# A change to a kernel

A Trainium2 kernel in Tile for eight cores. Each change is traced through the code before it is run; then its result is given, and at the end why.

## The inputs

From the reference program:

~~~python
D_MODEL = 1024
BATCH = 1
SEQ = 512
DEPTH = 1
CHUNK = 64
N_META = 16
LEAD_PAD = CHUNK - N_META
A_HEADS = 16
A_KV_HEADS = 4
A_GROUP = A_HEADS // A_KV_HEADS
A_HEAD_DIM = 64
WINDOW = 128
WINDOW_CHUNKS = WINDOW // CHUNK
G_HEADS = 8
G_DK = 128
G_DV = 128
CONV_K = 4
FFN_HIDDEN = -(-8 * D_MODEL // (3 * 256)) * 256
ALPHA = (2 * DEPTH) ** 0.25
BETA_INIT = (8 * DEPTH) ** -0.25
A_Q = A_HEADS * A_HEAD_DIM
A_KV = A_KV_HEADS * A_HEAD_DIM
G_QK = G_HEADS * G_DK
G_VW = G_HEADS * G_DV
SPLITS = (A_Q, A_KV, A_KV, G_QK, G_QK, G_VW, G_VW, G_HEADS, G_HEADS, D_MODEL, D_MODEL)
SPLIT_IDX = [int(i) for i in np.cumsum(SPLITS)[:-1]]
PROJ_WIDTH = int(sum(SPLITS))
CONV_CH = 2 * G_QK + G_VW
kernel_name = "hybrid_swa_sink_gdn_gated_merge_deepnorm"
_drawn_inputs = setup_float32
def setup_float32(seed: int = 0) -> dict:
    key = jax.random.key(0)
    ks = jax.random.split(key, 24)
    f32 = jnp.float32
    def nrm(k, shape, scale):
        return jax.random.normal(k, shape, f32) * scale
    dt = jnp.exp(jax.random.uniform(ks[9], (DEPTH, G_HEADS), f32, math.log(1e-3), math.log(1e-1)))
    return {
        'x': nrm(ks[0], (BATCH, SEQ, D_MODEL), 1.0),
        'meta': nrm(ks[1], (N_META, D_MODEL), 1.0),
        'ln_in_g': 1.0 + nrm(ks[2], (D_MODEL,), 0.02),
        'ln_in_b': nrm(ks[3], (D_MODEL,), 0.02),
        'w_in': nrm(ks[4], (DEPTH, D_MODEL, PROJ_WIDTH), D_MODEL ** -0.5),
        'b_in': nrm(ks[5], (DEPTH, PROJ_WIDTH), 0.02),
        'attn_sinks': nrm(ks[6], (DEPTH, A_HEADS), 1.0),
        'conv_w': nrm(ks[7], (DEPTH, CONV_K, CONV_CH), CONV_K ** -0.5),
        'a_log': jnp.log(jax.random.uniform(ks[8], (DEPTH, G_HEADS), f32, 1.0, 16.0)),
        'dt_bias': dt + jnp.log(-jnp.expm1(-dt)),
        'gdn_norm_g': 1.0 + nrm(ks[10], (DEPTH, G_DV), 0.02),
        'w_branch_a': nrm(ks[11], (DEPTH, A_Q, D_MODEL), BETA_INIT * A_Q ** -0.5),
        'w_branch_b': nrm(ks[12], (DEPTH, G_VW, D_MODEL), BETA_INIT * G_VW ** -0.5),
        'w_out': nrm(ks[13], (DEPTH, D_MODEL, D_MODEL), BETA_INIT * D_MODEL ** -0.5),
        'b_out': nrm(ks[14], (DEPTH, D_MODEL), 0.02),
        'ln1_g': 1.0 + nrm(ks[15], (DEPTH, D_MODEL), 0.02),
        'ln1_b': nrm(ks[16], (DEPTH, D_MODEL), 0.02),
        'w_ffn_in': nrm(ks[17], (DEPTH, D_MODEL, 2 * FFN_HIDDEN), D_MODEL ** -0.5),
        'w_ffn_out': nrm(ks[18], (DEPTH, FFN_HIDDEN, D_MODEL), BETA_INIT * FFN_HIDDEN ** -0.5),
        'ln2_g': 1.0 + nrm(ks[19], (DEPTH, D_MODEL), 0.02),
        'ln2_b': nrm(ks[20], (DEPTH, D_MODEL), 0.02),
    }
def setup_float32(seed=0):
    import zlib
    import numpy as np
    out = dict(_drawn_inputs(seed))
    spreads = {}
    factors = {'meta': 4.492,
     'ln_in_b': 2.799,
     'b_in': 8.0,
     'attn_sinks': 200.0,
     'gdn_norm_g': 27.684,
     'b_out': 3.285,
     'ln1_g': 2.746,
     'ln1_b': 2.758,
     'ln2_g': 22.744,
     'ln2_b': 23.696,
     'w_branch_a': 5.884}
    for name, (base, spread) in spreads.items():
        noise = np.random.default_rng([zlib.crc32(name.encode()), seed]).standard_normal(out[name].shape)
        drawn = base * np.exp(spread * noise) if base else spread * noise
        out[name] = __import__('jax').numpy.asarray(drawn.astype(out[name].dtype))
    for name, factor in factors.items():
        out[name] = (out[name] * factor).astype(out[name].dtype)
    return out
def setup_inputs():
    return {k: jnp.asarray(v).astype(jnp.bfloat16) for k, v in setup_float32(0).items()}
~~~

## The kernel

This version passes the check below. Parts that the changes do not touch are left out, as marked.

~~~python
from concourse import mybir
import concourse.bass as bass
BF = mybir.dt.bfloat16
F32 = mybir.dt.float32
AF = mybir.ActivationFunctionType
ALU = mybir.AluOpType
AX = mybir.AxisListType
GROUPS = [list(range(8))]
ALL = ("core_a", "core_b", "hbm")
ALPHA = 2.0 ** 0.25
NEG = -30000.0
TMP2K = {"x0", "x1", "x2", "x3", "xm", "xn", "tg", "ho", "h1", "tgf", "sgf", "y", "Pn", "PT", "wakd", "tz", "w_k", "w_v", "w_q", "w_z", "w_aq", "w_ga", "w_gb"}
BIG = {"w_branch_a", "w_branch_b", "w_out", "part", "prc", "fin"}
TMP1K = {"kTb", "vTb", "qTb", "kTth", "vTth", "qTth", "sqk", "sqq", "zs", "xo", "ma", "mb", "mg", "res", "rs2", "h1b", "yb_", "h1s", "ybs", "ybr", "P1", "P1T"}
ROT = {"Y": 4, "TT": 6, "Tn": 4}
def input_shard_spec():
    return {"w_ffn_out": (None, ALL, None)}
def kernel(tc, ins, outs):
    nc = tc.nc
    out = outs[0]
    pid = nc.partition_id()
    w_in, b_in = ins["w_in"], ins["b_in"]
    with tc.sbuf_pool(name="sb", bufs=1) as sb, tc.psum_pool(name="ps", bufs=8) as ps:
        uid = [0]
        def T(shape, dt=BF, name=None):
            uid[0] += 1
            if name in TMP2K:
                return sb.tile(shape, dt, name=f"{name}_{uid[0]}", tag="tmp2k", bufs=17)
            if name in TMP1K:
                return sb.tile(shape, dt, name=f"{name}_{uid[0]}", tag="tmp1k", bufs=12)
            if name in BIG:
                return sb.tile(shape, dt, name=f"{name}_{uid[0]}", tag="big16k", bufs=3)
            if name in ROT:
                return sb.tile(shape, dt, name=f"{name}_{uid[0]}", tag=name, bufs=ROT[name])
            return sb.tile(shape, dt, name=f"{name or 't'}_{uid[0]}")
        def P(dt=F32, name="p"):
            uid[0] += 1
            return ps.tile([128, 512 if dt == F32 else 1024], dt, name=f"{name}_{uid[0]}", tag="bank")
        V, S, G, PE = nc.vector, nc.scalar, nc.gpsimd, nc.tensor
        def mm(o, l, r, start=True, stop=True, **kw):
            return PE.matmul(o, l, r, start=start, stop=stop, **kw)
        S.preload_act_table_set("natural_log_exp_and_others")
        xt = [T([128, 1024], name=f"x{t}") for t in range(4)]
        xm = T([16, 1024], name="xm")
        for t in range(4):
            (nc.sync if t % 2 == 0 else nc.scalar).dma_start(out=xt[t][:], in_=ins["x"][0, t * 128:(t + 1) * 128, :])
        nc.sync.dma_start(out=xm[:], in_=ins["meta"][:, :])
        rows = T([48, 128], name="rows")
        G.dma_start(out=rows[0:8, :], in_=ins["ln_in_g"].rearrange("(k p) -> k p", p=128))
        G.dma_start(out=rows[8:16, :], in_=ins["ln_in_b"].rearrange("(k p) -> k p", p=128))
        G.dma_start(out=rows[16:20, :], in_=b_in[0, 1536:1536 + 4096].rearrange("(k c) -> k c", c=1024)[:, bass.ds(pid * 128, 128)])
        G.dma_start(out=rows[20:22, :], in_=b_in[0, 5648:5648 + 2048].rearrange("(k c) -> k c", c=1024)[:, bass.ds(pid * 128, 128)])
        G.dma_start(out=rows[22:23, :], in_=b_in[0:1, bass.ds(pid * 128, 128)])
        kv = pid // 2
        G.dma_start(out=rows[23:24, 0:64], in_=b_in[0:1, bass.ds(kv * 64 + 1024, 64)])
        G.dma_start(out=rows[23:24, 64:128], in_=b_in[0:1, bass.ds(kv * 64 + 1024, 64)])
        G.dma_start(out=rows[24:36, :], in_=ins["conv_w"][0].rearrange("j (k c) -> j k c", c=1024)[:, :, bass.ds(pid * 128, 128)])
        G.dma_start(out=rows[36:37, :], in_=ins["gdn_norm_g"][0:1, :])
        r1 = T([1, 512], name="r1")
        G.dma_start(out=r1[:, 0:1], in_=b_in[0:1, bass.ds(pid + 5632, 1)])
        G.dma_start(out=r1[:, 1:2], in_=b_in[0:1, bass.ds(pid + 5640, 1)])
        G.dma_start(out=r1[:, 2:3], in_=ins["dt_bias"][0:1, bass.ds(pid, 1)])
        G.dma_start(out=r1[:, 64:128], in_=b_in[0:1, bass.ds(kv * 64 + 1280, 64)])
        G.dma_start(out=r1[:, 128:256], in_=b_in[0:1, bass.ds(pid * 128 + 4608, 128)])
        alog = T([128, 1], name="alog")
        G.dma_start(out=alog[:], in_=ins["a_log"][0:1, bass.ds(pid, 1)].to_broadcast([128, 1]))
        snk = T([128, 1], name="snk")
        for hh in range(2):
            G.dma_start(out=snk[hh * 64:(hh + 1) * 64, :], in_=ins["attn_sinks"][0:1, bass.ds(pid * 2 + hh, 1)].to_broadcast([64, 1]))
        wab = T([128, 8, 2], name="wab")
        def wload(eng, col0, width=128, mult=None, name="w"):
            t_ = T([128, 8, width], name=name)
            off = (pid * 128 if mult is None else mult) + col0
            eng.dma_start(out=t_[:], in_=w_in[0, :, bass.ds(off, width)].rearrange("(k p) c -> p k c", p=128))
            return t_
        with nc.allow_non_contiguous_dma(reason="two columns"):
            nc.scalar.dma_start(out=wab[:, :, 0:1], in_=w_in[0, :, bass.ds(pid + 5632, 1)].rearrange("(k p) c -> p k c", p=128))
            nc.scalar.dma_start(out=wab[:, :, 1:2], in_=w_in[0, :, bass.ds(pid + 5640, 1)].rearrange("(k p) c -> p k c", p=128))
        w_k = wload(nc.sync, 2560, name="w_k")
        w_v = wload(nc.scalar, 3584, name="w_v")
        w_q = wload(nc.sync, 1536, name="w_q")
        w_z = wload(nc.scalar, 4608, name="w_z")
        w_aq = wload(nc.sync, 0, name="w_aq")
        w_ak = wload(nc.scalar, 1024, 64, kv * 64, name="w_ak")
        w_av = wload(nc.sync, 1280, 64, kv * 64, name="w_av")
        w_ga = wload(nc.scalar, 5648, name="w_ga")
        w_gb = wload(nc.sync, 6672, name="w_gb")
        xo = T([128, 512], name="xo")
        for hf in range(2):
            nc.scalar.dma_start(out=xo[hf * 64:(hf + 1) * 64, :], in_=ins["x"][0, bass.ds(pid * 64, 64), hf * 512:(hf + 1) * 512])
        def bload(eng, ap1, name):
            t_ = T([128, 512], name=name)
            for hf in range(2):
                eng.dma_start(out=t_[hf * 64:(hf + 1) * 64, :], in_=ap1[0:1, hf * 512:(hf + 1) * 512].to_broadcast([64, 512]))
            return t_
        lig = bload(nc.sync, ins["ln_in_g"][:].unsqueeze(0), "lig")
        lib = bload(nc.scalar, ins["ln_in_b"][:].unsqueeze(0), "lib")
        bo = bload(nc.sync, ins["b_out"], "bo")
        def wfull(eng, name):
            t_ = T([128, 8, 1024], name=name)
            for k in range(0, 8, 2):
                eng.dma_start(out=t_[:, k:k + 2, :], in_=ins[name][0, k * 128:(k + 2) * 128, :].rearrange("(k p) c -> p k c", p=128))
            return t_
        Wa = wfull(nc.sync, "w_branch_a")
        Wb = wfull(nc.scalar, "w_branch_b")
        Wo = wfull(nc.sync, "w_out")
        l1g = bload(nc.scalar, ins["ln1_g"], "l1g")
        l1b = bload(nc.scalar, ins["ln1_b"], "l1b")
        wfg = T([128, 8, 352], name="wfg")
        wfu = T([128, 8, 352], name="wfu")
        for k in range(0, 8, 4):
            nc.sync.dma_start(out=wfg[:, k:k + 4, :], in_=ins["w_ffn_in"][0, k * 128:(k + 4) * 128, bass.ds(pid * 352, 352)].rearrange("(k p) c -> p k c", p=128))
            nc.scalar.dma_start(out=wfu[:, k:k + 4, :], in_=ins["w_ffn_in"][0, k * 128:(k + 4) * 128, bass.ds(pid * 352 + 2816, 352)].rearrange("(k p) c -> p k c", p=128))
        wfo = T([128, 3, 1024], name="wfo")
        nc.sync.dma_start(out=wfo[:, 0:2, :], in_=ins["w_ffn_out"][0, 0:256, :].rearrange("(k p) c -> p k c", p=128))
        nc.scalar.dma_start(out=wfo[0:96, 2, :], in_=ins["w_ffn_out"][0, 256:352, :])
        l2g = bload(nc.scalar, ins["ln2_g"], "l2g")
        l2b = bload(nc.scalar, ins["ln2_b"], "l2b")
        onesf = T([128, 128], F32, "onesf")
        V.memset(onesf[:], 1.0)
        onesb = T([128, 128], BF, "onesb")
        V.memset(onesb[:], 1.0)
        zerob = T([128, 128], BF, "zerob")
        V.memset(zerob[:], 0.0)
        mhalf = T([128, 16], F32, "mhalf")
        V.memset(mhalf[:], -0.5)
        ident = T([128, 128], BF, "ident")
        G.affine_select(ident[:], onesb[:], pattern=[[-1, 128]], compare_op=ALU.is_equal, fill=0.0, base=0, channel_multiplier=1)
        U = T([128, 128], F32, "U")
        G.affine_select(U[:], onesf[:], pattern=[[1, 128]], compare_op=ALU.is_ge, fill=0.0, base=0, channel_multiplier=-1)
        SL = T([128, 128], F32, "SL")
        G.affine_select(SL[:], onesf[:], pattern=[[-1, 128]], compare_op=ALU.is_gt, fill=0.0, base=0, channel_multiplier=1)
        NGs = T([128, 128], BF, "NGs")
        G.affine_select(NGs[:], zerob[:], pattern=[[-1, 128]], compare_op=ALU.is_gt, fill=NEG, base=0, channel_multiplier=1)
        NGi = T([128, 128], BF, "NGi")
        G.affine_select(NGi[:], zerob[:], pattern=[[1, 128]], compare_op=ALU.is_ge, fill=NEG, base=0, channel_multiplier=-1)
        def blockdiag(b, name):
            t_ = T([128, 128], BF, name)
            n = 128 // b
            G.affine_select(t_[:].rearrange("p (a b) -> p a b", b=b), onesb[:].rearrange("p (a b) -> p a b", b=b),
                            pattern=[[-b, n], [0, b]], compare_op=ALU.is_ge, fill=0.0, base=0, channel_multiplier=1)
            G.affine_select(t_[:].rearrange("p (a b) -> p a b", b=b), t_[:].rearrange("p (a b) -> p a b", b=b),
                            pattern=[[b, n], [0, b]], compare_op=ALU.is_ge, fill=0.0, base=b - 1, channel_multiplier=-1)
            return t_
        bd = {b: blockdiag(b, f"bd{b}") for b in (8, 16, 32, 64)}
        bd[128] = onesb
        off = {}
        for b in (8, 16, 32, 64):
            off[b] = T([128, 128], BF, f"off{b}")
            V.tensor_tensor(off[b][:], bd[2 * b][:], bd[b][:], ALU.subtract)
        pairf = T([128, 128], F32, "pairf")
        V.memset(pairf[:], 0.5)
        pv = pairf[:].rearrange("p (h t) -> p h t", h=2)
        pair2 = T([128, 128], F32, "pair2")
        G.affine_select(pair2[:].rearrange("p (h t) -> p h t", h=2), pv, pattern=[[-64, 2], [-1, 64]], compare_op=ALU.is_equal, fill=0.0, base=0, channel_multiplier=1)
        pair3 = T([128, 128], F32, "pair3")
        G.affine_select(pair3[:].rearrange("p (h t) -> p h t", h=2), pv, pattern=[[64, 2], [-1, 64]], compare_op=ALU.is_equal, fill=0.0, base=-64, channel_multiplier=1)
        pair = T([128, 128], F32, "pair")
        V.tensor_tensor(pair[:], pair2[:], pair3[:], ALU.add)
        b16 = bd[16]
        sel = T([128, 4, 64], BF, "sel")
        V.memset(sel[:], 0.0)
        amod = T([128, 16], BF, "amod")
        V.tensor_reduce(amod[:], ident[:].rearrange("p (r a) -> p a r", a=16), axis=AX.X, op=ALU.max)
        for i in range(4):
            V.tensor_copy(sel[:, i, i * 16:(i + 1) * 16], amod[:])
        cmask = T([128, 8], BF, "cmask")
        V.tensor_copy(cmask[:], b16[:].rearrange("p (c m) -> p c m", m=16)[:, :, 0])
        negrow = T([1, 64], BF, "negrow")
        V.memset(negrow[:], NEG)
        pr = P(BF)
        PE.transpose(pr[:, 0:37], rows[0:37, :], ident[0:37, 0:37])
        cols = T([128, 37], F32, "cols")
        V.tensor_copy(cols[:], pr[:, 0:37])
        lg, lb = cols[:, 0:8], cols[:, 8:16]
        hb = T([128, 8], F32, "hb")
        V.tensor_scalar(hb[:, 0:2], cols[:, 20:22], 0.5, None, ALU.mult)
        V.tensor_scalar(hb[:, 2:3], cols[:, 22:23], 0.125, None, ALU.mult)
        dg = T([128, 12, 128], BF, "dg")
        for j in range(12):
            V.tensor_scalar(dg[:, j, :], ident[:], cols[:, 24 + j:25 + j], None, ALU.mult)
        hT = T([128, 8, 528], name="hT")
        def rstd_of(var, n, eps, rows_=128):
            ve = T([128, n], F32, "ve")
            V.tensor_scalar(ve[0:rows_, :], var, eps, None, ALU.add)
            r_ = T([128, n], F32, "rs")
            G.tensor_tensor(r_[0:rows_, :], ve[0:rows_, :], mhalf[0:rows_, 0:n], ALU.pow)
            return r_
        xn = []
        for t in range(5):
            src = xt[t] if t < 4 else xm
            R = 128 if t < 4 else 16
            st = T([128, 2, 6], F32, "st")
            for hf in range(2):
                V.bn_stats(st[0:R, hf, :], src[0:R, hf * 512:(hf + 1) * 512])
            mv = T([128, 2], F32, "mv")
            V.bn_aggr(mv[0:R, :], st[0:R, :, :])
            rs = rstd_of(mv[0:R, 1:2], 1, 1e-5, R)
            xn_ = T([128, 1024], BF, "xn")
            V.tensor_scalar(xn_[0:R, :], src[0:R, :], mv[0:R, 0:1], rs[0:R, :], ALU.subtract, ALU.mult)
            xn.append(xn_)
        for kp in range(4):
            pt = P(BF, "ptx")
            for kk in range(2):
                k = kp * 2 + kk
                for t in range(4):
                    PE.transpose(pt[:, kk * 512 + t * 128:kk * 512 + (t + 1) * 128], xn[t][:, k * 128:(k + 1) * 128], ident[:])
            for kk in range(2):
                k = kp * 2 + kk
                if kk == 0:
                    S.activation(hT[:, k, 16:528], pt[:, kk * 512:(kk + 1) * 512], AF.Identity, bias=lb[:, k:k + 1], scale=lg[:, k:k + 1])
                else:
                    V.tensor_scalar(hT[:, k, 16:528], pt[:, kk * 512:(kk + 1) * 512], lg[:, k:k + 1], lb[:, k:k + 1], ALU.mult, ALU.add)
        ptm = P(BF, "ptm")
        for k in range(8):
            PE.transpose(ptm[:, k * 16:(k + 1) * 16], xn[4][0:16, k * 128:(k + 1) * 128], ident[0:16, 0:16])
        tm_ = T([128, 8, 16], F32, "tm_")
        V.tensor_tensor(tm_[:], ptm[:, 0:128].rearrange("p (k m) -> p k m", m=16), lg.unsqueeze(2).to_broadcast([128, 8, 16]), ALU.mult)
        V.tensor_tensor(hT[:, :, 0:16], tm_[:], lb.unsqueeze(2).to_broadcast([128, 8, 16]), ALU.add)
        hmr = T([128, 8, 128], name="hmr")
        V.tensor_copy(hmr[:].rearrange("p k (r m) -> p k r m", m=16), hT[:, :, 0:16].unsqueeze(2).to_broadcast([128, 8, 8, 16]))
        def htok(k, t):
            return hT[:, k, 16 + t * 128:16 + (t + 1) * 128] if t < 4 else hmr[:, k, :]
        pab = P(name="pab")
        pabv = pab[:, 0:10].rearrange("p (t c) -> p t c", c=2)
        for t in range(5):
            for k in range(8):
                mm(pabv[:, t, :], htok(k, t), wab[:, k, :], start=(k == 0), stop=False)
            mm(pabv[:, t, 1:2], onesb[0:1, :], r1[:, 2:3], start=False, stop=False)
            mm(pabv[:, t, :], onesb[0:1, :], r1[:, 0:2], start=False, stop=True)
        sm = T([128, 16, 5], F32, "sm")
        V.tensor_scalar(sm[:, 0, :], pabv[:, :, 0], -1.0, 80.0, ALU.mult, ALU.min)
        S.activation(sm[:, 1, :], sm[:, 0, :], AF.Exp)
        V.tensor_scalar(sm[:, 2, :], sm[:, 1, :], 1.0, None, ALU.add)
        beta = sm[:, 3, :]
        V.reciprocal(beta, sm[:, 2, :])
        xa = sm[:, 4, :]
        V.tensor_copy(xa, pabv[:, :, 1])
        V.scalar_tensor_tensor(sm[:, 5, :], xa, -1.0, xa, ALU.mult, ALU.max)
        S.activation(sm[:, 6, :], sm[:, 5, :], AF.Exp, scale=-1.0)
        S.activation(sm[:, 7, :], sm[:, 6, :], AF.Ln, bias=1.0)
        V.scalar_tensor_tensor(sm[:, 8, :], xa, 0.0, sm[:, 7, :], ALU.max, ALU.add)
        ea = T([128, 1], F32, "ea")
        S.activation(ea[:], alog[:], AF.Exp)
        la = sm[:, 9, :]
        V.tensor_scalar(la, sm[:, 8, :], ea[:], -1.0, ALU.mult, ALU.mult)
        pg = P(name="pg")
        pgv = pg[:, 0:15].rearrange("p (a t) -> p a t", t=5)
        for a, m_ in enumerate((U, SL, onesf)):
            mm(pgv[:, a, 0:4], m_[:], la[:, 0:4])
            mm(pgv[:, a, 4:5], m_[0:16, :], la[0:16, 4:5])
        eg = T([128, 3, 5], F32, "eg")
        S.activation(eg[:], pgv, AF.Exp)
        UA = T([128, 5, 128], F32, "UA")
        for t in range(5):
            V.tensor_scalar(UA[:, t, :], U[:], la[:, t:t + 1], None, ALU.mult)
        Dm = T([128, 4, 128], BF, "Dm")
        DmT = T([128, 4, 128], BF, "DmT")
        pE, pET = P(name="pE"), P(name="pET")
        for t in range(4):
            sl = slice(t * 128, (t + 1) * 128)
            mm(pE[:, sl], UA[:, t, :], SL[:], stop=False)
            mm(pE[:, sl], ident[:], NGs[:], start=False)
            mm(pET[:, sl], SL[:], UA[:, t, :], stop=False)
            mm(pET[:, sl], ident[:], NGi[:], start=False)
        S.activation(Dm[:].rearrange("p t c -> p (t c)"), pE[:], AF.Exp)
        S.activation(DmT[:].rearrange("p t c -> p (t c)"), pET[:], AF.Exp)
        pEm = P(name="pEm")
        mm(pEm[0:16, 0:16], UA[0:16, 4, 0:16], SL[0:16, 0:16], stop=False)
        mm(pEm[0:16, 0:16], ident[0:16, 0:16], NGs[0:16, 0:16], start=False)
        Dmm = T([16, 16], BF, "Dmm")
        S.activation(Dmm[:], pEm[0:16, 0:16], AF.Exp)
        def proj_conv(w, bcol, jc, name):
            buf = T([128, 531], name=name + "b")
# ... lines 275 to 279 left out
            for k in range(8):
                mm(pm[:, 0:16], w[:, k, :], hT[:, k, 0:16], start=(k == 0), stop=(k == 7))
            V.tensor_scalar(buf[:, 3:19], pm[:, 0:16], bcol, None, ALU.add)
            S.activation(buf[:, 19:531], pj[:], AF.Identity, bias=bcol)
            pc = P(name="pc")
            for j in range(4):
# ... lines 286 to 289 left out
            th = T([128, 528], name=name + "th")
            S.activation(th[:, 0:16], pcm[:, 0:16], AF.Tanh, scale=0.5)
            S.activation(th[:, 16:528], pc[:], AF.Tanh, scale=0.5)
            o_ = T([128, 528], name=name)
            V.scalar_tensor_tensor(o_[:, 0:16], th[:, 0:16], 1.0, pcm[:, 0:16], ALU.add, ALU.mult)
            V.scalar_tensor_tensor(o_[:, 16:528], th[:, 16:528], 1.0, pc[:], ALU.add, ALU.mult)
            return o_
        kT = proj_conv(w_k, cols[:, 17:18], 1, "kT")
        vT = proj_conv(w_v, cols[:, 18:19], 2, "vT")
        qT = proj_conv(w_q, cols[:, 16:17], 0, "qT")
        def tl(a, t):
            return a[:, 16 + t * 128:16 + (t + 1) * 128]
        sqk = T([128, 528], name="sqk")
        V.tensor_tensor(sqk[:], kT[:], kT[:], ALU.mult)
        sqq = T([128, 512], name="sqq")
        V.tensor_tensor(sqq[:], qT[:, 16:528], qT[:, 16:528], ALU.mult)
        sqm = T([128, 128], name="sqm")
        V.tensor_copy(sqm[:].rearrange("p (r m) -> p r m", m=16), sqk[:, 0:16].unsqueeze(1).to_broadcast([128, 8, 16]))
        pss = P(name="pss")
        for t in range(4):
            mm(pss[:, t:t + 1], tl(sqk, t), onesb[:, 0:1])
        mm(pss[:, 4:5], sqm[:], onesb[:, 0:1])
        pG = P(name="pG")
        for t in range(4):
            mm(pG[:, t * 128:(t + 1) * 128], tl(kT, t), tl(kT, t))
        pGm = P(name="pGm")
        mm(pGm[0:16, 0:16], kT[:, 0:16], kT[:, 0:16])
        r = rstd_of(pss[:, 0:5], 5, 4e-6)
        cN, cV, cKb = sm[:, 10, :], sm[:, 11, :], sm[:, 12, :]
        V.scalar_tensor_tensor(cV, beta, 0.5, r[:], ALU.mult, ALU.mult)
        V.scalar_tensor_tensor(cN, cV, -2.0, r[:], ALU.mult, ALU.mult)
        V.tensor_tensor(cKb, cN, eg[:, 0, :], ALU.mult)
        def build_N(R, tiles, pGx, g0, Dx):
            n = len(tiles)
            Nn = T([R, n, R], name="Nn")
            for i, t in enumerate(tiles):
                V.scalar_tensor_tensor(Nn[:, i, :], pGx[0:R, g0 + i * R:g0 + (i + 1) * R], cN[0:R, t:t + 1], Dx[:, i, :], ALU.mult, ALU.mult)
            return Nn
        def inverse(R, n, Nn, top, ev):
            I_ = ident[0:R, 0:R]
            W_ = n * R
            def bc(m_):
                return m_[0:R, 0:R].unsqueeze(1).to_broadcast([R, n, R])
            def v3(p_):
                return p_[0:R, 0:W_].rearrange("p (n c) -> p n c", n=n)
            cp0, cp1 = ev
            pt_ = P(BF, "pNt")
            for i in range(n):
                PE.transpose(pt_[0:R, i * R:(i + 1) * R], Nn[:, i, :], I_)
            NT = T([R, n, R], name="NT")
            cp0(NT[:], v3(pt_))
            P1, P1T, A1T = (T([R, n, R], name=x) for x in ("P1", "P1T", "A1T"))
            V.tensor_tensor(P1[:], Nn[:], bc(bd[8]), ALU.mult)
            V.tensor_tensor(P1T[:], NT[:], bc(bd[8]), ALU.mult)
            G.tensor_tensor(A1T[:], P1T[:], bc(ident), ALU.add)
            offT = {}
            b = 8
# ... lines 347 to 351 left out
            for i in range(n):
                c = slice(i * R, (i + 1) * R)
                mm(pa[0:R, c], P1T[:, i, :], P1[:, i, :])
                mm(pb[0:R, c], P1[:, i, :], P1T[:, i, :])
            P2, P2T = T([R, n, R], name="P2"), T([R, n, R], name="P2T")
            cp0(P2[:], v3(pa))
# ... lines 358 to 365 left out
            Y, TT = T([R, n, R], name="Y"), T([R, n, R], name="TT")
# ... lines 367 to 369 left out
            while True:
# ... lines 371 to 382 left out
                TT = TT2
# ... lines 384 to 390 left out
                Y = T([R, n, R], name="Y")
                cp0(Y[:], v3(pa))
                b *= 2
        cps = lambda o_, i_: S.copy(o_, i_)
        cpv = lambda o_, i_: V.tensor_copy(o_, i_)
        groups = [(0, 1), (2, 3)]
        TTs = {}
        for gi, tiles in enumerate(groups):
            Nn = build_N(128, tiles, pG, gi * 256, Dm[:, gi * 2:gi * 2 + 2, :])
            TTs[gi] = inverse(128, 2, Nn, 64, (cpv, cps) if gi == 0 else (cps, cpv))
        NnM = build_N(16, (4,), pGm, 0, Dmm[:].unsqueeze(1))
        TTm = inverse(16, 1, NnM, 8, (cps, cpv))
        def to_nat(src, name):
            p_ = P(BF, name)
            for t in range(4):
                PE.transpose(p_[:, t * 128:(t + 1) * 128], tl(src, t), ident[:])
            PE.transpose(p_[0:16, 512:640], src[:, 0:16], ident[:])
            return p_
        def bcol(c_):
            return c_.unsqueeze(2).to_broadcast([128, 4, 128])
        def r4(p_):
            return p_[:, 0:512].rearrange("p (t c) -> p t c", t=4)
        pk = to_nat(kT, "pk")
        VK = T([128, 4, 256], name="VK")
# ... lines 415 to 417 left out
        Kdm = T([16, 128], name="Kdm")
        V.tensor_scalar(Kdm[:], pk[0:16, 512:640], eg[0:16, 1, 4:5], None, ALU.mult)
        pvv = to_nat(vT, "pv")
        V.tensor_tensor(VK[:, :, 0:128], r4(pvv), bcol(cV[:, 0:4]), ALU.mult)
        Vm = T([16, 128], name="Vm")
        V.tensor_scalar(Vm[:], pvv[0:16, 512:640], cV[0:16, 4:5], None, ALU.mult)
        pq = P(BF, "pq")
        for t in range(4):
            PE.transpose(pq[:, t * 128:(t + 1) * 128], tl(qT, t), ident[:])
        qn = T([128, 4, 128], name="qn")
        V.tensor_tensor(qn[:], r4(pq), bcol(eg[:, 0, 0:4]), ALU.mult)
# ... lines 429 to 431 left out
        AT = T([128, 4, 128], name="AT")
# ... lines 433 to 442 left out
        for t in range(4):
            p_ = P(name="puw")
            mm(p_[:, 0:256], TTs[t // 2][:, t % 2, :], VK[:, t, :])
            uw[t] = T([128, 256], name="uw")
            (cps if t % 2 else cpv)(uw[t][:], p_[:, 0:256])
            p2 = P(name="pml")
            if t < 3:
                mm(p2[:, 0:128], uw[t][:, 128:256], Kd[:, t, :])
            mm(p2[:, 128:256], qn[:, t, :], ident[:], stop=False)
            mm(p2[:, 128:256], uw[t][:, 128:256], AT[:, t, :], start=False)
            mq = T([128, 256], name="mq")
            if t < 3:
                (cpv if t % 2 else cps)(mq[:], p2[:, 0:256])
            else:
                cps(mq[:, 128:256], p2[:, 128:256])
            ML[t], QT[t] = mq[:, 0:128], mq[:, 128:256]
        pz = P(name="pz")
        for t in range(4):
            for k in range(8):
                mm(pz[:, t * 128:(t + 1) * 128], htok(k, t), w_z[:, k, :], start=(k == 0), stop=False)
            mm(pz[:, t * 128:(t + 1) * 128], onesb[0:1, :], r1[:, 128:256], start=False)
        tz = T([128, 512], name="tz")
        S.activation(tz[:], pz[:], AF.Tanh, scale=0.5)
        zs = T([128, 512], name="zs")
        V.scalar_tensor_tensor(zs[:], tz[:], 1.0, pz[:], ALU.add, ALU.mult)
        pqq = P(name="pqq")
        for t in range(4):
            mm(pqq[:, t:t + 1], sqq[:, t * 128:(t + 1) * 128], onesb[:, 0:1])
        eqc = T([128, 4], F32, "eqc")
        V.tensor_scalar(eqc[:], pqq[:, 0:4], 4e-6, 1.28e-4, ALU.add, ALU.mult)
# ... lines 473 to 475 left out
        for t in range(4):
# ... lines 477 to 479 left out
            if t < 3:
# ... lines 481 to 485 left out
                St = S2
            S.activation(junk[:], po[:, 0:128], AF.Square, accum_out=oss[:, t:t + 1])
            ve = T([128, 1], F32, "ve2")
            V.scalar_tensor_tensor(ve[:], oss[:, t:t + 1], 1.0 / 128, eqc[:, t:t + 1], ALU.mult, ALU.add)
            fr = T([128, 1], F32, "fr")
            G.tensor_tensor(fr[:], ve[:], mhalf[:, 0:1], ALU.pow)
            V.scalar_tensor_tensor(ybn[:, t, :], po[:, 0:128], fr[:], zs[:, t * 128:(t + 1) * 128], ALU.mult, ALU.mult)
        pyb = P(BF, "pyb")
        for t in range(4):
            PE.transpose(pyb[:, t * 128:(t + 1) * 128], ybn[:, t, :], ident[:])
        ybs = T([128, 8, 64], name="ybs")
        V.tensor_scalar(ybs[:].rearrange("p s c -> p (s c)"), pyb[:, 0:512], cols[:, 36:37], 0.5, ALU.mult, ALU.mult)
        paq = P(name="paq")
        for k in range(8):
            mm(paq[:], w_aq[:, k, :], hT[:, k, 16:528], start=(k == 0), stop=(k == 7))
        Qb = T([128, 8, 2, 64], name="Qb")
        V.memset(Qb[:].rearrange("p a b c -> p (a b c)"), 0.0)
        for hh in range(2):
            sl = slice(hh * 64, (hh + 1) * 64)
            S.activation(Qb[sl, :, hh, :], paq[sl, :].rearrange("p (c q) -> p c q", q=64), AF.Identity, bias=hb[sl, 2:3], scale=0.125)
        wakd = T([128, 8, 128], name="wakd")
        V.tensor_copy(wakd[:].rearrange("p k (r c) -> p k r c", r=2), w_ak[:].unsqueeze(2).to_broadcast([128, 8, 2, 64]))
        pak = P(name="pak")
        pakm = P(name="pakm")
        for k in range(8):
            mm(pak[:], wakd[:, k, :], hT[:, k, 16:528], start=(k == 0), stop=(k == 7))
        for k in range(8):
            mm(pakm[:, 0:16], wakd[:, k, :], hT[:, k, 0:16], start=(k == 0), stop=(k == 7))
        akT = T([128, 528], name="akT")
        S.activation(akT[:, 16:528], pak[:], AF.Identity, bias=cols[:, 23:24])
        V.tensor_scalar(akT[:, 0:16], pakm[:, 0:16], cols[:, 23:24], None, ALU.add)
        pav = P(name="pav")
        for c in range(8):
            cs = slice(c * 64, (c + 1) * 64)
            if c == 0:
                mm(pav[0:64, cs], onesb[0:1, 0:64], r1[:, 64:128])
                for k in range(8):
                    mm(pav[64:128, cs], hT[:, k, 16:80], w_av[:, k, :], start=(k == 0), stop=False)
# ... lines 524 to 565 left out
        Pn = T([128, 8, 128], name="Pn")
# ... lines 567 to 572 left out
        PT = T([128, 8, 128], name="PT")
# ... lines 574 to 587 left out
        for gi, w in enumerate((w_ga, w_gb)):
# ... lines 589 to 593 left out
            V.tensor_scalar(snd[:, :, gi, :], tg[:].rearrange("p (s c) -> p s c", c=64), 0.5, 0.5, ALU.mult, ALU.add)
        def xchg(dst, src, kind, pattern):
            with tc.collective(replica_groups=GROUPS, shared_outs=[dst], sems=1) as cc:
                (recv,) = cc.sems
                inc = cc.remote_dma_broadcast_einops(dst, src, remote_sem=recv, **{kind: pattern})
                cc.wait_inc(recv, inc, acquire=[dst])
        rcv = T([128, 8, 192], name="rcv")
        xchg(rcv[:], snd[:].rearrange("p s a c -> p s (a c)"), "rearrange", "R p S f -> S p R f")
        ybr = T([128, 8, 64], name="ybr")
        xchg(ybr[:], ybs[:], "rearrange", "R p S f -> S p R f")
        def ln_half(src, eps=1e-5):
            st_ = T([128, 6], F32, "sth")
            V.bn_stats(st_[:], src)
# ... lines 607 to 622 left out
        ho = T([128, 512], F32, "ho")
# ... lines 624 to 626 left out
        res = T([128, 512], name="res")
# ... lines 628 to 632 left out
        ma = T([128, 8, 64], name="ma")
        V.tensor_tensor(ma[:], pba[:].rearrange("p (a c) -> p a c", c=64), rcv[:, :, 0:64], ALU.mult)
        pbb = P(name="pbb")
        mg = T([128, 8, 64], name="mg")
        mb = T([128, 8, 64], name="mb")
# ... lines 638 to 648 left out
        h1 = T([128, 512], F32, "h1")
        V.tensor_scalar(h1[:], pmx[:], ms[:, 0:1], rr[:], ALU.subtract, ALU.mult)
        V.tensor_tensor(h1[:], h1[:], l1g[:], ALU.mult)
        h1b = T([128, 512], BF, "h1b")
# ... lines 653 to 656 left out
        h1s = T([128, 8, 64], name="h1s")
        for hf in range(2):
# ... lines 659 to 663 left out
        for f in range(3):
            R = 128 if f < 2 else 96
# ... lines 666 to 677 left out
        for i in range(4):
            for hf in range(2):
                pf = P(name="pf")
                for f in range(3):
                    R = 128 if f < 2 else 96
# ... lines 683 to 686 left out
        rs2 = T([128, 512], name="rs2")
# ... lines 688 to 697 left out
        yb_ = T([128, 512], BF, "yb_")
# ... lines 699 to 701 left out
        for hf in range(2):
# ... lines 703 to 706 left out
~~~

## The check

Each version is built for the chip and then run in the instruction-level simulator with its race detector on. The run must end, and the outputs must be finite and agree with the reference within bounds. A version can fail by a data race, a semaphore race, a deadlock, NaN or inf, wrong values, a read of memory that it has not written, or a refusal by the build. The simulator fills memory that was never written with NaN and refuses most reads of bytes that still belong to an earlier tile. Tile gives a tile its slot at its first write; tiles of one tag take their slots in the order in which the code first writes them, while other ready work may be reordered; a deadlock over slots is found when the kernel is built. The race detector takes semaphore waits and drains, with what follows from them, as order. Queue order serves between TensorE's matmuls and transposes, except in the row-tile case below; on another engine it does not order a compute instruction's write after an earlier compute instruction's read, whatever the distance. It also counts as data races, when nothing orders them, two engines on one PSUM bank and 32-partition quadrant, reads included; two matmuls from different row tiles of one tiling mode into one bank and quadrant; and two Pool instructions in which different Q7 cores both read or both write the same 16 partitions, the cores being counted from each operand's start partition. A wait on an engine's compute instruction covers its earlier compute instructions. Most reads of SBUF or PSUM bytes last written under another tensor's name are refused, padding included.

## Change 1, to the kernel above

~~~diff
--- before.py
+++ after.py
@@ -9,9 +9,9 @@
 ALL = ("core_a", "core_b", "hbm")
 ALPHA = 2.0 ** 0.25
 NEG = -30000.0
-TMP2K = {"x0", "x1", "x2", "x3", "xm", "xn", "tg", "ho", "h1", "tgf", "sgf", "y", "Pn", "PT", "wakd", "tz", "w_k", "w_v", "w_q", "w_z", "w_aq", "w_ga", "w_gb"}
+TMP2K = {"x0", "x1", "x2", "x3", "xm", "xn", "tg", "ho", "h1", "tgf", "sgf", "y", "Pn", "PT", "wakd", "tz", "w_k", "w_v", "w_q", "w_z", "w_aq", "w_ga", "w_gb", "jk"}
 BIG = {"w_branch_a", "w_branch_b", "w_out", "part", "prc", "fin"}
-TMP1K = {"kTb", "vTb", "qTb", "kTth", "vTth", "qTth", "sqk", "sqq", "zs", "xo", "ma", "mb", "mg", "res", "rs2", "h1b", "yb_", "h1s", "ybs", "ybr", "P1", "P1T"}
+TMP1K = {"kTb", "vTb", "qTb", "kTth", "vTth", "qTth", "sqk", "sqq", "zs", "xo", "ma", "mb", "mg", "res", "rs2", "h1b", "yb_", "h1s", "ybs", "ybr", "wz", "P1", "P1T"}
 ROT = {"Y": 4, "TT": 6, "Tn": 4}
 def input_shard_spec():
     return {"w_ffn_out": (None, ALL, None)}
@@ -40,92 +40,91 @@
         def mm(o, l, r, start=True, stop=True, **kw):
             return PE.matmul(o, l, r, start=start, stop=stop, **kw)
         S.preload_act_table_set("natural_log_exp_and_others")
+        onesf = T([128, 128], F32, "onesf")
+        V.memset(onesf[:], 1.0)
+        onesb = T([128, 128], BF, "onesb")
+        V.memset(onesb[:], 1.0)
+        ident = T([128, 128], BF, "ident")
+        G.affine_select(ident[:], onesb[:], pattern=[[-1, 128]], compare_op=ALU.is_equal, fill=0.0, base=0, channel_multiplier=1)
         xt = [T([128, 1024], name=f"x{t}") for t in range(4)]
         xm = T([16, 1024], name="xm")
-        for t in range(4):
-            (nc.sync if t % 2 == 0 else nc.scalar).dma_start(out=xt[t][:], in_=ins["x"][0, t * 128:(t + 1) * 128, :])
-        nc.sync.dma_start(out=xm[:], in_=ins["meta"][:, :])
         rows = T([48, 128], name="rows")
-        G.dma_start(out=rows[0:8, :], in_=ins["ln_in_g"].rearrange("(k p) -> k p", p=128))
-        G.dma_start(out=rows[8:16, :], in_=ins["ln_in_b"].rearrange("(k p) -> k p", p=128))
+        r1 = T([1, 512], name="r1")
+        kv = pid // 2
+        LD = nc.sync
+        for t in range(2):
+            LD.dma_start(out=xt[t][:], in_=ins["x"][0, t * 128:(t + 1) * 128, :])
+        S.dma_start(out=xm[:], in_=ins["meta"][:, :])
+        S.dma_start(out=rows[0:8, :], in_=ins["ln_in_g"].rearrange("(k p) -> k p", p=128))
+        S.dma_start(out=rows[8:16, :], in_=ins["ln_in_b"].rearrange("(k p) -> k p", p=128))
+        for t in range(2, 4):
+            LD.dma_start(out=xt[t][:], in_=ins["x"][0, t * 128:(t + 1) * 128, :])
         G.dma_start(out=rows[16:20, :], in_=b_in[0, 1536:1536 + 4096].rearrange("(k c) -> k c", c=1024)[:, bass.ds(pid * 128, 128)])
+        G.dma_start(out=rows[24:36, :], in_=ins["conv_w"][0].rearrange("j (k c) -> j k c", c=1024)[:, :, bass.ds(pid * 128, 128)])
         G.dma_start(out=rows[20:22, :], in_=b_in[0, 5648:5648 + 2048].rearrange("(k c) -> k c", c=1024)[:, bass.ds(pid * 128, 128)])
         G.dma_start(out=rows[22:23, :], in_=b_in[0:1, bass.ds(pid * 128, 128)])
-        kv = pid // 2
         G.dma_start(out=rows[23:24, 0:64], in_=b_in[0:1, bass.ds(kv * 64 + 1024, 64)])
         G.dma_start(out=rows[23:24, 64:128], in_=b_in[0:1, bass.ds(kv * 64 + 1024, 64)])
-        G.dma_start(out=rows[24:36, :], in_=ins["conv_w"][0].rearrange("j (k c) -> j k c", c=1024)[:, :, bass.ds(pid * 128, 128)])
-        G.dma_start(out=rows[36:37, :], in_=ins["gdn_norm_g"][0:1, :])
-        r1 = T([1, 512], name="r1")
-        G.dma_start(out=r1[:, 0:1], in_=b_in[0:1, bass.ds(pid + 5632, 1)])
-        G.dma_start(out=r1[:, 1:2], in_=b_in[0:1, bass.ds(pid + 5640, 1)])
+        S.dma_start(out=rows[36:37, :], in_=ins["gdn_norm_g"][0:1, :])
+        with nc.allow_non_contiguous_dma(reason="single values"):
+            G.dma_start(out=r1[:, 0:2].unsqueeze(2), in_=b_in[0:1, 5632:5648].rearrange("o (a c) -> o a c", c=8)[:, :, bass.ds(pid, 1)])
         G.dma_start(out=r1[:, 2:3], in_=ins["dt_bias"][0:1, bass.ds(pid, 1)])
-        G.dma_start(out=r1[:, 64:128], in_=b_in[0:1, bass.ds(kv * 64 + 1280, 64)])
-        G.dma_start(out=r1[:, 128:256], in_=b_in[0:1, bass.ds(pid * 128 + 4608, 128)])
-        alog = T([128, 1], name="alog")
-        G.dma_start(out=alog[:], in_=ins["a_log"][0:1, bass.ds(pid, 1)].to_broadcast([128, 1]))
-        snk = T([128, 1], name="snk")
-        for hh in range(2):
-            G.dma_start(out=snk[hh * 64:(hh + 1) * 64, :], in_=ins["attn_sinks"][0:1, bass.ds(pid * 2 + hh, 1)].to_broadcast([64, 1]))
+        S.dma_start(out=r1[:, 4:5], in_=ins["a_log"][0:1, bass.ds(pid, 1)])
+        S.dma_start(out=r1[:, 5:7], in_=ins["attn_sinks"][0:1, bass.ds(pid * 2, 2)])
+        S.dma_start(out=r1[:, 64:128], in_=b_in[0:1, bass.ds(kv * 64 + 1280, 64)])
+        S.dma_start(out=r1[:, 128:256], in_=b_in[0:1, bass.ds(pid * 128 + 4608, 128)])
         wab = T([128, 8, 2], name="wab")
         def wload(eng, col0, width=128, mult=None, name="w"):
             t_ = T([128, 8, width], name=name)
             off = (pid * 128 if mult is None else mult) + col0
             eng.dma_start(out=t_[:], in_=w_in[0, :, bass.ds(off, width)].rearrange("(k p) c -> p k c", p=128))
             return t_
+        w_k = wload(LD, 2560, name="w_k")
         with nc.allow_non_contiguous_dma(reason="two columns"):
-            nc.scalar.dma_start(out=wab[:, :, 0:1], in_=w_in[0, :, bass.ds(pid + 5632, 1)].rearrange("(k p) c -> p k c", p=128))
-            nc.scalar.dma_start(out=wab[:, :, 1:2], in_=w_in[0, :, bass.ds(pid + 5640, 1)].rearrange("(k p) c -> p k c", p=128))
-        w_k = wload(nc.sync, 2560, name="w_k")
-        w_v = wload(nc.scalar, 3584, name="w_v")
-        w_q = wload(nc.sync, 1536, name="w_q")
-        w_z = wload(nc.scalar, 4608, name="w_z")
-        w_aq = wload(nc.sync, 0, name="w_aq")
-        w_ak = wload(nc.scalar, 1024, 64, kv * 64, name="w_ak")
-        w_av = wload(nc.sync, 1280, 64, kv * 64, name="w_av")
-        w_ga = wload(nc.scalar, 5648, name="w_ga")
-        w_gb = wload(nc.sync, 6672, name="w_gb")
+            for i_ in range(2):
+                LD.dma_start(out=wab[:, :, i_:i_ + 1], in_=w_in[0, :, bass.ds(pid + 5632 + 8 * i_, 1)].rearrange("(k p) c -> p k c", p=128))
+        w_v = wload(LD, 3584, name="w_v")
+        w_q = wload(LD, 1536, name="w_q")
+        w_aq = wload(LD, 0, name="w_aq")
+        w_ak = wload(LD, 1024, 64, kv * 64, name="w_ak")
+        w_av = wload(LD, 1280, 64, kv * 64, name="w_av")
+        w_z = wload(LD, 4608, name="w_z")
+        w_ga = wload(LD, 5648, name="w_ga")
+        w_gb = wload(LD, 6672, name="w_gb")
         xo = T([128, 512], name="xo")
         for hf in range(2):
-            nc.scalar.dma_start(out=xo[hf * 64:(hf + 1) * 64, :], in_=ins["x"][0, bass.ds(pid * 64, 64), hf * 512:(hf + 1) * 512])
+            LD.dma_start(out=xo[hf * 64:(hf + 1) * 64, :], in_=ins["x"][0, bass.ds(pid * 64, 64), hf * 512:(hf + 1) * 512])
         def bload(eng, ap1, name):
             t_ = T([128, 512], name=name)
             for hf in range(2):
                 eng.dma_start(out=t_[hf * 64:(hf + 1) * 64, :], in_=ap1[0:1, hf * 512:(hf + 1) * 512].to_broadcast([64, 512]))
             return t_
-        lig = bload(nc.sync, ins["ln_in_g"][:].unsqueeze(0), "lig")
-        lib = bload(nc.scalar, ins["ln_in_b"][:].unsqueeze(0), "lib")
-        bo = bload(nc.sync, ins["b_out"], "bo")
+        lig = bload(LD, ins["ln_in_g"][:].unsqueeze(0), "lig")
+        lib = bload(LD, ins["ln_in_b"][:].unsqueeze(0), "lib")
+        bo = bload(LD, ins["b_out"], "bo")
         def wfull(eng, name):
             t_ = T([128, 8, 1024], name=name)
-            for k in range(0, 8, 2):
-                eng.dma_start(out=t_[:, k:k + 2, :], in_=ins[name][0, k * 128:(k + 2) * 128, :].rearrange("(k p) c -> p k c", p=128))
+            for k in range(0, 8, 4):
+                eng.dma_start(out=t_[:, k:k + 4, :], in_=ins[name][0, k * 128:(k + 4) * 128, :].rearrange("(k p) c -> p k c", p=128))
             return t_
-        Wa = wfull(nc.sync, "w_branch_a")
-        Wb = wfull(nc.scalar, "w_branch_b")
-        Wo = wfull(nc.sync, "w_out")
-        l1g = bload(nc.scalar, ins["ln1_g"], "l1g")
-        l1b = bload(nc.scalar, ins["ln1_b"], "l1b")
+        Wa = wfull(LD, "w_branch_a")
+        Wb = wfull(LD, "w_branch_b")
+        Wo = wfull(LD, "w_out")
+        l1g = bload(LD, ins["ln1_g"], "l1g")
+        l1b = bload(LD, ins["ln1_b"], "l1b")
         wfg = T([128, 8, 352], name="wfg")
         wfu = T([128, 8, 352], name="wfu")
-        for k in range(0, 8, 4):
-            nc.sync.dma_start(out=wfg[:, k:k + 4, :], in_=ins["w_ffn_in"][0, k * 128:(k + 4) * 128, bass.ds(pid * 352, 352)].rearrange("(k p) c -> p k c", p=128))
-            nc.scalar.dma_start(out=wfu[:, k:k + 4, :], in_=ins["w_ffn_in"][0, k * 128:(k + 4) * 128, bass.ds(pid * 352 + 2816, 352)].rearrange("(k p) c -> p k c", p=128))
+        for w_, o_ in ((wfg, 0), (wfu, 2816)):
+            LD.dma_start(out=w_[:], in_=ins["w_ffn_in"][0, :, bass.ds(pid * 352 + o_, 352)].rearrange("(k p) c -> p k c", p=128))
         wfo = T([128, 3, 1024], name="wfo")
-        nc.sync.dma_start(out=wfo[:, 0:2, :], in_=ins["w_ffn_out"][0, 0:256, :].rearrange("(k p) c -> p k c", p=128))
-        nc.scalar.dma_start(out=wfo[0:96, 2, :], in_=ins["w_ffn_out"][0, 256:352, :])
-        l2g = bload(nc.scalar, ins["ln2_g"], "l2g")
-        l2b = bload(nc.scalar, ins["ln2_b"], "l2b")
-        onesf = T([128, 128], F32, "onesf")
-        V.memset(onesf[:], 1.0)
-        onesb = T([128, 128], BF, "onesb")
-        V.memset(onesb[:], 1.0)
+        LD.dma_start(out=wfo[:, 0:2, :], in_=ins["w_ffn_out"][0, 0:256, :].rearrange("(k p) c -> p k c", p=128))
+        LD.dma_start(out=wfo[0:96, 2, :], in_=ins["w_ffn_out"][0, 256:352, :])
+        l2g = bload(LD, ins["ln2_g"], "l2g")
+        l2b = bload(LD, ins["ln2_b"], "l2b")
         zerob = T([128, 128], BF, "zerob")
         V.memset(zerob[:], 0.0)
         mhalf = T([128, 16], F32, "mhalf")
         V.memset(mhalf[:], -0.5)
-        ident = T([128, 128], BF, "ident")
-        G.affine_select(ident[:], onesb[:], pattern=[[-1, 128]], compare_op=ALU.is_equal, fill=0.0, base=0, channel_multiplier=1)
         U = T([128, 128], F32, "U")
         G.affine_select(U[:], onesf[:], pattern=[[1, 128]], compare_op=ALU.is_ge, fill=0.0, base=0, channel_multiplier=-1)
         SL = T([128, 128], F32, "SL")
@@ -168,14 +167,30 @@
         V.tensor_copy(cmask[:], b16[:].rearrange("p (c m) -> p c m", m=16)[:, :, 0])
         negrow = T([1, 64], BF, "negrow")
         V.memset(negrow[:], NEG)
+        warm = P(name="warm")
+        wz = T([128, 512], name="wz")
+        V.memset(wz[:], 0.0)
+        for i in range(9):
+            mm(warm[:], wz[:, 0:128], wz[:])
+        prl = P(BF)
+        PE.transpose(prl[:, 0:16], rows[0:16, :], ident[0:16, 0:16])
+        colsl = T([128, 16], F32, "colsl")
+        V.tensor_copy(colsl[:], prl[:, 0:16])
+        lg, lb = colsl[:, 0:8], colsl[:, 8:16]
         pr = P(BF)
         PE.transpose(pr[:, 0:37], rows[0:37, :], ident[0:37, 0:37])
         cols = T([128, 37], F32, "cols")
         V.tensor_copy(cols[:], pr[:, 0:37])
-        lg, lb = cols[:, 0:8], cols[:, 8:16]
         hb = T([128, 8], F32, "hb")
         V.tensor_scalar(hb[:, 0:2], cols[:, 20:22], 0.5, None, ALU.mult)
         V.tensor_scalar(hb[:, 2:3], cols[:, 22:23], 0.125, None, ALU.mult)
+        psk = P(name="psk")
+        mm(psk[:, 0:8], onesb[0:1, :], r1[:, 0:8])
+        alog = T([128, 1], F32, "alog")
+        V.tensor_copy(alog[:], psk[:, 4:5])
+        snk = T([128, 1], F32, "snk")
+        for hh in range(2):
+            V.tensor_copy(snk[hh * 64:(hh + 1) * 64, :], psk[hh * 64:(hh + 1) * 64, 5 + hh:6 + hh])
         dg = T([128, 12, 128], BF, "dg")
         for j in range(12):
             V.tensor_scalar(dg[:, j, :], ident[:], cols[:, 24 + j:25 + j], None, ALU.mult)
@@ -186,19 +201,31 @@
             r_ = T([128, n], F32, "rs")
             G.tensor_tensor(r_[0:rows_, :], ve[0:rows_, :], mhalf[0:rows_, 0:n], ALU.pow)
             return r_
-        xn = []
-        for t in range(5):
+        eps5 = T([128, 1], F32, "eps5")
+        V.memset(eps5[:], 1e-5)
+        xn = [None] * 5
+        for t in (4, 0, 1, 2, 3):
             src = xt[t] if t < 4 else xm
             R = 128 if t < 4 else 16
-            st = T([128, 2, 6], F32, "st")
-            for hf in range(2):
-                V.bn_stats(st[0:R, hf, :], src[0:R, hf * 512:(hf + 1) * 512])
             mv = T([128, 2], F32, "mv")
-            V.bn_aggr(mv[0:R, :], st[0:R, :, :])
-            rs = rstd_of(mv[0:R, 1:2], 1, 1e-5, R)
-            xn_ = T([128, 1024], BF, "xn")
-            V.tensor_scalar(xn_[0:R, :], src[0:R, :], mv[0:R, 0:1], rs[0:R, :], ALU.subtract, ALU.mult)
-            xn.append(xn_)
+            lv = T([128, 2], F32, "lv")
+            if t in (1, 3):
+                jk = T([128, 1024], BF, "jk")
+                nm = T([128, 1], F32, "nm")
+                ss = T([128, 1], F32, "ss")
+                S.activation(jk[:], src[:], AF.Copy, scale=-1.0 / 1024, accum_out=nm[:])
+                S.activation(jk[:], src[:], AF.Square, bias=nm[:], accum_out=ss[:])
+                S.activation(lv[:, 0:1], ss[:], AF.Ln, bias=eps5[:], scale=1.0 / 1024)
+                V.tensor_scalar(mv[:, 0:1], nm[:], -1.0, None, ALU.mult)
+            else:
+                st = T([128, 2, 6], F32, "st")
+                for hf in range(2):
+                    V.bn_stats(st[0:R, hf, :], src[0:R, hf * 512:(hf + 1) * 512])
+                V.bn_aggr(mv[0:R, :], st[0:R, :, :])
+                S.activation(lv[0:R, 0:1], mv[0:R, 1:2], AF.Ln, bias=eps5[0:R, :])
+            S.activation(lv[0:R, 1:2], lv[0:R, 0:1], AF.Exp, scale=-0.5)
+            xn[t] = T([128, 1024], BF, "xn")
+            V.tensor_scalar(xn[t][0:R, :], src[0:R, :], mv[0:R, 0:1], lv[0:R, 1:2], ALU.subtract, ALU.mult)
         for kp in range(4):
             pt = P(BF, "ptx")
             for kk in range(2):
~~~

### Trace

1. Hunks, in diff order.
 - Pool sets: `jk` joins tag tmp2k (17 slots), and `wz` joins tmp1k (12 slots).
 - Prologue: `onesf`, `onesb` and `ident` move up. The loads are reissued from sync, scalar and gpsimd. `r1` gains columns 4 and 5:7, and columns 0:2 arrive in one DMA. The direct loads of `alog` and `snk` go away. `wfull`, `wfg` and `wfu` use larger DMAs.
 - Constants: a warm-up bank `warm` fed by `wz`; `prl`/`colsl` for the LN columns; `psk` broadcasting `r1[:, 0:8]`; `alog` and `snk` become F32 copies out of `psk`.
 - Layer norm: tile order is 4, 0, 1, 2, 3. ScalarE computes the statistics of tiles 1 and 3, and rstd comes from Ln and Exp.

2. Does the second `jk` deadlock tmp2k? First writes by DMA are x0, x1, xm, x2, x3, w_k, w_v, w_q, w_aq, w_z, w_ga, w_gb, which fill 12 slots. Then come xn[4] (13), xn[0] (14), jk for t=1 (15), xn[1] (16) and xn[2] (17). The jk for t=3 is the 18th and xn[3] the 19th. By then xm, x0, x1 and the first jk have had their last reader, for example `V.tensor_scalar(xn[t][0:R, :], src[0:R, :], ...)` at t=4 and t=0. None of those readers depends on a later tmp2k tile, so slots come free. No cycle exists here.

3. Does `wz` upset tmp1k? The printed order is xo, wz, then the buffers of `proj_conv`, then sqk and sqq, then P1 and P1T. The three `b` and three `th` tiles make xo through qTth eight, sqk and sqq make ten, and the first P1 and P1T make twelve. The second P1 needs a released slot, and `wz` is free after the ninth warm matmul. Its 1024 bytes are below the 1062 bytes of a `kTb`. The added tile only comes and goes early.

4. PSUM: are there too many banks at once? `warm`, `prl`, `pr` and `psk` each take one of 8 slots. `warm` ends after nine matmuls from one row tile, each with start=True, which TensorE runs in program order. `prl`, `pr` and `psk` end at the VectorE copies. No bank is shared, since each tile is a whole bank: 512 F32 or 1024 BF is 2 KiB.

5. `rows` coverage: 0:8 and 8:16 come from scalar; 16:20, 24:36, 20:22, 22:23 and both halves of 23:24 from gpsimd; 36:37 from scalar. `rows[0:16, :]` and `rows[0:37, :]` are thus written in full. The transposes write BF from BF. For `prl`, 16 elements make eight aligned pairs. For `pr`, the odd 37 zeroes one further half-word, which nothing reads.

6. `r1` coverage, since its reads have changed. The writers are `r1[:, 0:2]`, `r1[:, 2:3]`, `r1[:, 4:5]`, `r1[:, 5:7]`, `r1[:, 64:128]` and `r1[:, 128:256]`. The tile is `T([1, 512], name="r1")`, outside every shared tag, and no memset of it is printed. The old readers used 0:2, 2:3, 64:128 and 128:256, all written.

7. The new reader is `mm(psk[:, 0:8], onesb[0:1, :], r1[:, 0:8])`. Its moving operand covers columns 0 to 7. Columns 0, 1, 2, 4, 5 and 6 are written; column 3 (bytes 6:8) and column 7 (bytes 14:16) are not. Could a load spill into them? `b_in[0:1, 5632:5648]` viewed as (a c) with c=8 and one column taken gives exactly two elements, into 0:2. `attn_sinks` at `bass.ds(pid * 2, 2)` gives two, into 5:7. Neither reaches column 3 or 7.

8. Does the consumer side excuse it? With K=1 each output column depends only on its own input column, so `psk[:, 3]` and `psk[:, 7]` would hold NaN while 4, 5 and 6 hold right values. The copies read `psk[:, 4:5]`, `psk[:, 5:6]` and `psk[:, 6:7]`, so outputs would not be polluted. The matmul itself still fetches two elements never written, on every core and under every schedule. The check names such a read as a failure in itself.

9. Remaining places, `snk` and `alog`: partitions 0-63 take column 5 and 64-127 take column 6, heads 2·pid and 2·pid+1 as before. VectorE reads F32 PSUM into F32 SBUF. The reads of `snk` are left out; `alog` feeds `S.activation(ea[:], alog[:], AF.Exp)`, which takes F32.

10. Statistics on ScalarE: `AF.Copy` with scale -1/1024 accumulates nm = -mean. Square with bias nm sums (x-mean)², and Ln with scale 1/1024 and bias eps5 gives ln(var+eps). Exp at -0.5 gives rstd. `mv[:, 0:1]` is -nm. `mv[:, 1:2]` stays unwritten in tiles 1 and 3 but only the bn branch reads it. The double write of `jk` and the reads of `nm` and `ss` on the same engine need a wait or an explicit drain; for the reads, the Trainium skill's VectorE page warns that a ScalarE accumulator used by the next op as `scale` is read stale without a semaphore. Tile tracks these accesses and supplies the waits.

11. t=4 uses R=16: mv, lv, `eps5[0:R, :]` and xn[4] are all limited to 16 rows, and the transposes read `xn[4][0:16, ...]`. Loop order is harmless since `xn` is indexed.

12. Larger loads: `wfull` with k=0 and 4 covers all 1024 rows. `wfg` and `wfu` take all eight k blocks at offsets 0 and 2816. `wab` takes columns pid+5632 and pid+5640, as before.

13. Weighing: slots, banks, the new arithmetic and the load coverage hold. The certain fault is the matmul over `r1[:, 0:8]`, whose columns 3 and 7 have no writer. It comes early in the run, ahead of any output. NaN on the way is the same event seen one step later; the uninitialised read is met first. The forecast is a failure by a read of never-written memory.

Verdict before the run: it reads memory that it has not written, or goes out of bounds (chance of passing: 10 in 100).

### Result

The version read memory that it had not written, or went out of bounds.

~~~text
concourse.bass_interp.WorkerFailure: Worker process crashed during simulation: 1 (exit code 1), 2 (exit code 1), 3 (exit code 1), 4 (exit code 1), 5 (exit code 1), 6 (exit code 1), 7 (exit code 1), 8 (exit code 1)
Worker 1 raised RuntimeError: Attempt to read data for sbuf tensor r1_10_120 (id: 15) accessed memory that's partially uninitialized
(The other workers' errors are in this exception's `raised`, and on stderr.)
~~~

## Trying a fix

Step 7 found it: the message's sbuf tensor `r1_10_120` is the tile `r1`, and its partially uninitialized elements are columns 3 and 7 under `r1[:, 0:8]`. Every `psk` reader needs only columns 4 to 6, so the matmul should span exactly those.

~~~diff
--- before.py
+++ after.py
@@ -186,5 +186,5 @@
         V.tensor_scalar(hb[:, 2:3], cols[:, 22:23], 0.125, None, ALU.mult)
         psk = P(name="psk")
-        mm(psk[:, 0:8], onesb[0:1, :], r1[:, 0:8])
+        mm(psk[:, 4:7], onesb[0:1, :], r1[:, 4:7])
         alog = T([128, 1], F32, "alog")
         V.tensor_copy(alog[:], psk[:, 4:5])
~~~

Columns 4, 5 and 6 are all loaded, and the copies read `psk` at 4:5, 5:6 and 6:7, so neither side meets an unwritten byte. The patch adds no tile, slot or wait. The remaining risk is a fault hidden behind the first one, in the ScalarE statistics or in the left-out readers of the now F32 `snk`. The printed code shows none, so a pass is likely. Chance of passing: 89 in 100.

The patched version passed the check.

The run confirms that the read of `r1` was the only fault the check met; the patched version was not run on a chip. The patch cures the fault: the unwritten columns are no longer read. It gives up nothing, since the broadcast of `a_log` and the sinks through `psk` stays, with no tile or wait added. The other printed reads of `r1` stay inside written columns, so no second place needs mending.

## Why change 1 failed

The deciding rule is the check's: a matmul's read of memory that was never written fails, even where no later line uses the result. Before the change the loads left gaps in `r1` too, but each printed read stayed inside a loaded range, and `alog` and `snk` were loaded directly by DMA, without passing through `r1`.

On a chip only the checker's objection would remain. By the Trainium skill's TensorE page a matmul computes `lhsT.T @ rhs`; with one contraction row each output column depends on its own input column alone. Stray values would reach `psk` columns 3 and 7, while the copies take only 4, 5 and 6 (chip behaviour not run).

The trace in hindsight. The forecast was right, by the right cause. Steps 6 and 7 decided it, by listing the writers of `r1` and comparing them with the new range.

One wording in step 2 is off: it gives the first `jk` a last reader, while the printed code only writes `jk`, so its last access is the Square activation's write; the conclusion that the slot comes free stands.

Step 3's slot order passes through the partly left-out `proj_conv` and `inverse`, and step 9 notes that the readers of `snk` are left out. The patched version differs from the failing one only in the matmul line, so its pass settles in the simulator the doubts over slots, banks, the ScalarE statistics and the larger loads. The trace named no second fault.

To carry over. When small values are packed into one row and a single matmul broadcasts a range of it, list the columns that the loads write and compare them with the whole range read, gaps between used columns included.
